# A change to a kernel

A Trainium2 kernel in raw Bass. Each change is traced through the code before it is run; then its result is given, and at the end why.

## The inputs

From the reference program:

~~~python
D_MODEL = 2048
BATCH = 1
SEQ = 256
DEPTH = 1
MIX_WIDTH = D_MODEL
HGRN_HEADS = 8
HGRN_KDIM = 128
HGRN_VDIM = MIX_WIDTH // 2 // HGRN_HEADS
HGRN_CHUNK = 64
ATTN_HEADS = 8
ATTN_HEAD_DIM = MIX_WIDTH // 2 // ATTN_HEADS
IDX_HEADS = 16
IDX_DIM = 64
DSA_TOPK = 256
DSA_QBLOCK = 64
N_MEM = 256
CROSS_HEADS = 4
CROSS_HEAD_DIM = 128
CROSS_WIDTH = CROSS_HEADS * CROSS_HEAD_DIM
D_FF = 4 * D_MODEL
EPS = 1e-6
HG_K = HGRN_HEADS * HGRN_KDIM
HG_V = HGRN_HEADS * HGRN_VDIM
ATT_W = ATTN_HEADS * ATTN_HEAD_DIM
SPLIT_SIZES = (HG_K, HG_K, HG_V, HG_V, ATT_W, ATT_W, ATT_W, IDX_HEADS * IDX_DIM, IDX_DIM, IDX_HEADS)
SPLIT_POINTS = tuple(int(p) for p in np.cumsum(SPLIT_SIZES)[:-1])
IN_WIDTH = int(sum(SPLIT_SIZES))
OUT_WIDTH = HG_V + ATT_W
DEPTH_2 = 2
MEM_LEN = 256
HEAD_DIM = 128
MIX_W = D_MODEL
MEM_HEADS = 4
MEM_W = MEM_HEADS * HEAD_DIM
POOL_W = MIX_W - MEM_W
POOL_WINDOWS = (2, 4, 8, 16)
POOL_GROUPS = len(POOL_WINDOWS)
POOL_GC = POOL_W // POOL_GROUPS
def setup_inputs(seed=0):
    out = dict(first_inputs(seed))
    for name, value in second_inputs(seed + 1).items():
        if name != "x":
            out[name + "_2"] = value
    return out
def setup_inputs(seed=0):
    import zlib
    import numpy as np
    out = dict(_drawn_inputs(seed))
    spreads = {}
    factors = {'hgrn_lb_logits': 8.0,
     'hgrn_onorm': 5.572,
     'attn_qnorm': 8.0,
     'attn_knorm': 8.0,
     'norm_cross': 8.0,
     'mem_norm': 8.0,
     'xq_norm': 8.0,
     'xk_norm': 8.0,
     'norm_mlp': 3.155,
     'norm_g_2': 2.871,
     'mem_norm_g_2': 8.0,
     'a_pool_scale_2': 4.517,
     'kv_norm_g_2': 8.0,
     'cmp_pe_2': 6.907}
    for name, (base, spread) in spreads.items():
        noise = np.random.default_rng([zlib.crc32(name.encode()), seed]).standard_normal(out[name].shape)
        drawn = base * np.exp(spread * noise) if base else spread * noise
        out[name] = __import__('jax').numpy.asarray(drawn.astype(out[name].dtype))
    for name, factor in factors.items():
        out[name] = (out[name] * factor).astype(out[name].dtype)
    return out
~~~

## The kernel

This version passes the check below. Parts that the changes do not touch are left out, as marked.

~~~python
from contextlib import ExitStack
import concourse.bass as bass
from concourse import mybir
F32 = mybir.dt.float32
I32 = mybir.dt.int32
F32R = mybir.dt.float32r
ALU = mybir.AluOpType
ACT = mybir.ActivationFunctionType
AX = mybir.AxisListType.X
P = 128
D = 2048
KT = D // P
T = 256
TH = T // P
HD = 128
FF_PART = 2048
EPS = 1e-6
ATT_SCALE = HD ** -0.5
RING = 4
CHUNK = 2048
UNITS = 4
NEG = -1e30
TAKEN = -3e38
TOPK = 64
IDX_HEADS = 16
IDX_SCALE = IDX_HEADS ** -0.5 * 64 ** -0.5
CMP_LEN, CMP_STRIDE = 32, 16
N_CMP = (T - CMP_LEN) // CMP_STRIDE + 1
ROPE_THETA = 500000.0
ROT = HD // 4
POOL_WINDOWS = (2, 4, 8, 16)
CHUNK_T = 64
LEVELS = (1, 2, 4, 8, 16, 32, 64)
TWO_PI_PARTS = (6.28125, 0.0019354820251464844, -1.7484556025237907e-07)
def spread(ap, dim, count):
    shape = list(ap.shape)
    shape[dim] = count
    return ap.broadcast_to(shape)
class Gemm:
    def __init__(self, b0, blocks, g0, groups, rows, width):
        self.b0, self.blocks, self.g0, self.groups, self.rows, self.width = b0, blocks, g0, groups, rows, width
        self.units = 8 * blocks // groups
    def made(self, n=0):
        return 8 * self.b0 + self.units * (n + 1)
    def unit(self, u):
        half = (self.rows + 1) // 2
        return (0, half) if u % 2 == 0 else (half, self.rows - half)
# ... lines 48 to 64 left out
def build_program(nc, a):
    PLAN = plan_stream()
    ctx = ExitStack()
    with ctx:
        def sb(name, shape, dt=F32):
            return ctx.enter_context(nc.sbuf_tensor(name, shape, dt))
        def sem(name):
            return ctx.enter_context(nc.semaphore(name))
# ... lines 73 to 100 left out
        tok_rstd = sb("tok_rstd", [P, 8])
        kcmpT = sb("kcmpT", [P, 64])
        bank = [ctx.enter_context(nc.psum_tensor(f"bank{i}", [P, 512], F32)) for i in range(8)]
# ... lines 104 to 115 left out
        act_order = sem("act_order")
# ... lines 117 to 120 left out
        rows_turned = sem("rows_turned")
# ... lines 122 to 131 left out
        head_root = sem("head_root")
        head_normed = sem("head_normed")
# ... lines 134 to 172 left out
        G_KV, G_FINAL = slice(0, 16), slice(16, 32)
        G_POOL, G_LB = slice(32, 44), slice(44, 60)
        G_ONORM, G_QN, G_KN, G_XQ, G_XK = 60, 61, 62, 63, 64
        hgrn_v = proj[:, 48:56, :].rearrange("p a t -> p (a t)").rearrange("p (h n) -> p h n", h=TH)
        attn_v = proj[:, 0:8, :].rearrange("p a t -> p (a t)").rearrange("p (h n) -> p h n", h=TH)
        def values_at(tile):
            return proj[:, tile:tile + 4, :].rearrange("p a t -> p (a t)").rearrange("p (h n) -> p h n", h=TH)
        cross_v, mem_v0, sel_v, win_v, mem_v1 = (values_at(t) for t in (12, 52, 12, 20, 60))
        tokens = scratch[:, 0:TH * D].rearrange("p (h n) -> p h n", h=TH)
# ... lines 182 to 201 left out
        def zpe(x, c):
            n = CMP_LEN * 4 * N_CMP
            return x[:, 8 * c:8 * c + 8, :].rearrange("p a t -> p (a t)")[:, 0:n].rearrange("p (l n) -> p l n", l=CMP_LEN)
        ROPE_TURNS = ([(proj[0:ROT, t:t + 2, :], 2, None) for t in (8, 10, 16, 18)]
# ... lines 206 to 210 left out
        MIX_PAIRS, CROSS_PAIRS = range(0, 8), range(8, 12)
        class Item:
            def __init__(self, q, k, v, widths, out, mask=None, gate=None, first=True, last=True):
                self.q, self.k, self.v, self.widths, self.out = q, k, v, widths, out
                self.mask, self.gate, self.first, self.last = mask, gate, first, last
        CAUSAL, FULL, CMP = (P, T), (T, T), (N_CMP, N_CMP)
# ... lines 217 to 220 left out
        DSA = range(0, 8)
# ... lines 222 to 224 left out
        CROSS = range(8, 12)
# ... lines 226 to 244 left out
        NSA = range(16, 52)
# ... lines 246 to 248 left out
        MEM1 = range(52, 56)
        outs_before = [sum(it.last for it in items[:n]) for n in range(len(items) + 1)]
        operands, x_made = [("mix", 4), ("cross_mem", 4), ("mem0", 4), ("mix_y", 4), ("cross", 4),
                            ("mem1", 4), ("cross_y", 1), ("mlp", 4), ("pool", 4), ("pooled", 4), ("pool_y", 4), ("kv", 4),
                            ("blocks", 2), ("nsa", 4), ("nsa_y", 4)], {}
        total = 0
        for name, n in operands:
            x_made[name] = total
            total += n
        def hg_tiles(hg):
            return pair_tile(2 * hg), pair_tile(8 + 2 * hg)
        def pair_tile(n, step=2):
            return proj[:, n:n + step, :].rearrange("p a t -> p (a t)")
        STEPS = len(LEVELS) + 2
        def units_of(*names):
            return [(name, k) for name in names for k in range(8 * PLAN[name].blocks)]
        def side_by_side(units, steps):
            return [units[len(units) * n // steps:len(units) * (n + 1) // steps] for n in range(steps)]
        LEAD = 4
        ROPED = 6
        SILU_STEP = 46
        HGRN_OUT_STEPS, IDX_STEPS = 6, IDX_HEADS
        BESIDE_INDEX = units_of("attn_v")
        BESIDE_MIX_HEADS = units_of("cross_k", "cross_v")
        BESIDE_DSA = units_of("mem_k0", "mem_v0")
        BESIDE_CROSS = units_of("mem_k1", "mem_v1")
        CROSS_HEADS = 8
        TOKENS_FIRST = ("attn_v", "cross_v", "mem_v0", "mem_v1", "nsa_gate")
        NEW_OPERAND = {"cross_k": "cross_mem", "mem_k0": "mem0", "mem_k1": "mem1"}
        BESIDE_NSA = units_of("nsa_zq", "nsa_qm", "nsa_zm")
        def exps_before(hg, s):
            return 2 * (len(LEVELS) + 1) * hg + 2 * min(s, len(LEVELS))
        @block.sync
        def _(sp):
            x_rows = a["x"].rearrange("a (h p) n -> p (a h) n", p=P)
            mem_rows = a["mem"].rearrange("a (h p) n -> p (a h) n", p=P)
            mem2_rows = a["mem_2"].rearrange("a (h p) n -> p (a h) n", p=P)
            sp.dma_start(tokens, x_rows).then_inc(tokens_in, 16)
            row = 0
            def gain(name, rows, view, slot):
                nonlocal row
                sp.dma_start(gain_rows[row:row + rows, slot, :], view).then_inc(gains_in, 16)
                row += rows
# ... lines 292 to 302 left out
            gain("cmp_pe_2", 64, a["cmp_pe_2"].rearrange("i l d -> (i l) d"), 2)
            def stream(name, source, between=None):
                g = PLAN[name]
                def block_of(n, b, more):
                    for j in range(4):
                        need = 8 * b + 2 * j - 2 * RING + 2
                        if need > 0:
                            sp.wait_ge(low_ready, need + more)
                        dst = ring[:, j, 0:g.rows * g.width].rearrange("p (k n) -> p k n", k=g.rows)
                        sp.dma_start(dst, source(n, j)).then_inc(landed[j], 16)
                peel = g.blocks if g.blocks < 3 else int(g.b0 == 0)
                for n in range(peel):
                    if n == 1 and between:
                        between()
                    block_of(n, g.b0 + n, 0)
                if peel < g.blocks:
                    with sp.Fori(0, g.blocks - peel) as i:
                        block_of(i + peel, g.b0 + peel, i * 8)
            def columns(w, col0):
                w3 = w.rearrange("(k p) n -> p k n", p=P)
                return lambda n, j: w3[:, 4 * j:4 * j + 4, bass.ds(n * 512 + col0, 512)]
            w_in = a["w_in"].rearrange("l k n -> (l k) n")
            stream("hgrn_qf", columns(w_in, 0))
# ... lines 326 to 330 left out
            def load_memory():
                sp.wait_ge(hg_done, 4)
                sp.dma_start(tokens, mem_rows).then_inc(tokens_in, 16)
            stream("attn_v", columns(w_in, 6144), load_memory)
            w_mem = a["w_mem_kv_2"].rearrange("l k n -> (l k) n")
            stream("cross_k", columns(a["wk_x"].rearrange("l k n -> (l k) n"), 0))
            stream("cross_v", columns(a["wv_x"].rearrange("l k n -> (l k) n"), 0))
            sp.wait_ge(rows_turned, 16)
            sp.dma_start(tokens, mem2_rows).then_inc(tokens_in, 16)
            stream("mem_k0", columns(w_mem[0:D, :], 0))
            stream("mem_v0", columns(w_mem[0:D, :], 512))
# ... lines 342 to 380 left out
            sp.wait_ge(final_kept, 8)
            sp.dma_start(a["out"].rearrange("a (h p) n -> p (a h) n", p=P), tokens).then_inc(out_stored, 16)
            sp.wait_ge(out_stored, 16)
        @block.gpsimd
        def _(pool):
            count = [0]
            def then(ins):
                count[0] += 1
                ins.then_inc(pool_order, 1)
                pool.wait_ge(pool_order, count[0])
            def select(out, pattern, base, per_row, op=ALU.is_ge, fill=0.0):
                then(pool.affine_select(out=out, in_=out, compare_op=op, fill=fill, base=base,
                                        pattern=pattern, channel_multiplier=per_row))
# ... lines 394 to 420 left out
                def block_of(b, more):
                    for u in range(8):
                        r0, rows = g.unit(u)
                        n = rows * g.width
                        pool.wait_ge(high_ready, 8 * b + u + 1 + more)
                        pool.tensor_tensor(w_low[:, u % UNITS, 0:n], ring[:, u // 2, r0 * g.width:r0 * g.width + n],
                                           w_high[:, u % UNITS, 0:n], ALU.subtract).then_inc(low_ready, 1)
# ... lines 428 to 436 left out
        def _(pe):
            def group_free(g, more=0):
                if g >= 2:
                    pe.wait_ge(evacuated, g - 1 + more)
            def parts(u, g):
                rows = g.unit(u)[1]
                return (w[:, u % UNITS, 0:rows * g.width].rearrange("p (k n) -> p k n", k=rows)
                        for w in (w_high, w_low))
            def accumulate(out, w, x, start, stop, tokens_first=False):
                (wh, wl), (xh, xl) = w, x
                for n, (a_, b_) in enumerate(((wh, xh), (wh, xl), (wl, xh))):
                    lhs, rhs = (b_, a_) if tokens_first else (a_, b_)
                    mm = pe.matmul(out, lhs, rhs, start=start and n == 0, stop=stop and n == 2,
                                   skip_group_check=True)
                return mm
            def features_unit(g, b, u, pair, x, first, of, more=0):
                pe.wait_ge(low_ready, 8 * b + u + 1 + more)
                wh, wl = parts(u, g)
                r0, rows = g.unit(u)
                for k in range(rows):
                    kt = first + r0 + k
                    for f in range(g.width // P):
                        cols = slice(f * P, f * P + P)
                        mm = accumulate(pair[f // 2][:, (f % 2) * T:(f % 2) * T + T],
                                        (wh[:, k, cols], wl[:, k, cols]), x(kt),
                                        start=(kt == 0 and f % 2 == 0), stop=(kt == of - 1))
                mm.then_inc(units_used, 1)
            def tokens_unit(g, b, u, pair, x, first, of, more=0):
                pe.wait_ge(low_ready, 8 * b + u + 1 + more)
                wh, wl = parts(u, g)
                r0, rows = g.unit(u)
                for k in range(rows):
                    kt = first + r0 + k
                    xh, xl = x(kt)
                    for h in range(TH):
                        t = slice(h * P, h * P + P)
                        mm = accumulate(pair[h][:, 0:g.width], (wh[:, k, :], wl[:, k, :]), (xh[:, t], xl[:, t]),
                                        start=(kt == 0), stop=(kt == of - 1), tokens_first=True)
                mm.then_inc(units_used, 1)
            def pair_of(g):
                return bank[2 * (g % 2)], bank[2 * (g % 2) + 1]
            def product(name, unit, x, made=None, ready=x_ready):
                g = PLAN[name]
                def block_of(n, more, more_groups, wait):
                    group_free(g.g0 + n, more_groups)
                    for u in range(8):
                        if wait and u % 2 == 0:
                            pe.wait_ge(ready, made + u // 2 + 1)
                        unit(g, g.b0 + n, u, pair_of(g.g0 + n), x, 4 * (u // 2), KT, more)
# ... lines 486 to 501 left out
            def turn_rows():
                for n in range(KT // 2):
                    m = turned[0]
                    if m >= 3:
                        pe.wait_ge(rows_kept, m - 2)
                    for c in range(2):
                        for h in range(TH):
                            mm = pe.transpose(bank[5 + m % 3][:, c * T + h * P:c * T + h * P + P],
                                              tokens[:, h, (2 * n + c) * P:(2 * n + c) * P + P], ident[:, :])
                    mm.then_inc(rows_turned, 1)
                    turned[0] += 1
# ... lines 513 to 515 left out
            def norm_sum(squares=scratch):
                n = normed[0]
                for c in range(4):
                    pe.wait_ge(norm_squares, 4 * n + c + 1)
                    for k in range(4):
                        kt = 4 * c + k
                        mm = pe.matmul(bank[4][:, 0:T], ones[:, :], squares[:, kt * T:kt * T + T],
                                       start=(kt == 0), stop=(kt == KT - 1))
                mm.then_inc(norm_sums, 1)
                normed[0] += 1
            def head_sum(pairs):
                for n in pairs:
                    pe.wait_ge(head_squares, n + 1)
                    if n >= 2:
                        pe.wait_ge(head_root, n - 1)
                    pe.matmul(bank[4 + n % 2][:, :], ones[:, :], head_sq[:, n % 2, :], start=True, stop=True)\
                      .then_inc(head_sums, 1)
            def scores(n):
                it = items[n]
                if n >= 2:
                    pe.wait_ge(exp_ready, n - 1)
                for h in range(TH):
                    w = it.widths[h]
                    mm = pe.matmul(bank[4 + n % 2][:, h * T:h * T + w], it.q[:, h * P:h * P + P],
                                   it.k[:, 0:w], start=True, stop=True)
                mm.then_inc(scores_ready, 1)
            def turned_col(s, h):
                return P + h * P if s == 0 else (0 if h == 0 else 3 * P)
# ... lines 544 to 575 left out
            def one_unit(name, k):
                g, n, u = PLAN[name], k // 8, k % 8
                if u == 0:
                    group_free(g.g0 + n)
                if name in NEW_OPERAND and u % 2 == 0:
                    pe.wait_ge(x_ready, x_made[NEW_OPERAND[name]] + u // 2 + 1)
                unit = tokens_unit if name in TOKENS_FIRST else features_unit
                unit(g, g.b0 + n, u, pair_of(g.g0 + n), operand, 4 * (u // 2), KT)
            def attend_step(which, n):
                first, end = which[0], which[-1] + 1
                if n < end:
                    scores(n)
                if first <= n - 1 < end:
                    turn_probs(n - 1)
                if first <= n - 2 < end:
                    weigh_values(n - 2)
            def attend(which, units=()):
                for n, beside in enumerate(side_by_side(units, len(which) + 2)):
                    for name, k in beside:
                        one_unit(name, k)
                    if which[0] + n == MEM1[0]:
                        pe.wait_ge(evacuated, PLAN["nsa_qm"].g0 + 1)
                    attend_step(which, which[0] + n)
# ... lines 599 to 645 left out
            def hgrn_sum(m):
                pe.wait_ge(hg_square, m + 1)
                if m:
                    pe.wait_ge(hg_root, m)
                pe.matmul(bank[5][:, :], ones[:, :], hg_osq, start=True, stop=True).then_inc(hg_sum, 1)
            def index_logits(n):
                if n >= 2:
                    pe.wait_ge(idx_relu, n - 1)
                r = slice(64 * (n % 2), 64 * (n % 2) + 64)
                q = proj[:, 40 + n // 2, :]
                pe.matmul(bank[4 + n % 2][:, 0:P], q[r, 0:P], ikT[r, 0:P], start=True, stop=True)
                pe.matmul(bank[4 + n % 2][:, P:P + T], q[r, P:T], ikT[r, :], start=True, stop=True)\
                  .then_inc(idx_logits, 1)
            pe.wait_ge(hg_placed, 4 * STEPS + 1)
            for n, beside in enumerate(side_by_side(BESIDE_INDEX, HGRN_OUT_STEPS + IDX_STEPS)):
                for name, k in beside:
                    one_unit(name, k)
# ... lines 663 to 671 left out
                if n == 6:
                    pe.wait_ge(idx_keys, 2)
                    pe.wait_ge(hg_root, 4)
                if n >= HGRN_OUT_STEPS:
                    index_logits(n - HGRN_OUT_STEPS)
            pe.wait_ge(idx_relu, IDX_HEADS)
            def heads(pairs, units):
                for k, beside in enumerate(side_by_side(units, len(pairs) + 1)):
                    for name, u in beside:
                        one_unit(name, u)
                    if k < len(pairs):
                        head_sum(pairs[k:k + 1])
            def turned_memory(units, scaled):
                pe.wait_ge(rows_scaled, scaled)
                turn_rows()
                for name, u in units[:LEAD]:
                    one_unit(name, u)
                pe.wait_ge(rows_kept, turned[0])
            turned_memory(BESIDE_MIX_HEADS, 1)
            heads(MIX_PAIRS, BESIDE_MIX_HEADS[LEAD:])
            turned_memory(BESIDE_DSA, 2)
            pe.wait_ge(head_normed, 8)
            attend(DSA, BESIDE_DSA[LEAD:])
            product("mix_out", features_unit, operand, made=x_made["mix_y"])
            norm_sum(proj[:, 16:32, :].rearrange("p a t -> p (a t)"))
            product("cross_q", features_unit, operand, made=x_made["cross"])
            turned_memory(BESIDE_CROSS, 2)
            heads(CROSS_PAIRS, BESIDE_CROSS[LEAD:CROSS_HEADS])
            pe.wait_ge(head_normed, 12)
            attend(CROSS, BESIDE_CROSS[CROSS_HEADS:])
            g = PLAN["cross_out"]
            pe.wait_ge(x_ready, x_made["cross_y"] + 1)
            for u in range(8):
                if u % 2 == 0:
                    group_free(g.g0 + u // 2)
                features_unit(g, g.b0, u, pair_of(g.g0 + u // 2), operand, 0, 4)
# ... lines 708 to 717 left out
            for u in range(8):
# ... lines 719 to 722 left out
                features_unit(g, g.b0, u, pair_of(g.g0 + j),
                              lambda kt: (x_high[:, 3 * j + kt, :], x_low[:, 3 * j + kt, :]), 0, 3)
            product("out0", features_unit, operand, made=x_made["pool_y"])
            norm_sum()
# ... lines 727 to 736 left out
            def swap_halves(x, width):
                n = swaps[0]
                if n >= 2:
                    pe.wait_ge(rope_done, n - 1)
                pe.matmul(bank[5 + n % 2][0:ROT, 0:width], swap[:, :], x, start=True, stop=True)\
                  .then_inc(rope_swapped, 1)
                swaps[0] += 1
# ... lines 744 to 785 left out
            for n, (name, k) in enumerate(BESIDE_NSA[:ROPED]):
                one_unit(name, k)
                swap_halves(proj[0:ROT, 24 + 2 * n:26 + 2 * n, :], 2 * T)
            pe.wait_ge(rope_done, len(ROPE_TURNS))
            attend(range(NSA[0], MEM1[-1] + 1), BESIDE_NSA[ROPED:])
            product("out1", features_unit, operand, made=x_made["nsa_y"])
# ... lines 792 to 802 left out
        def _(act):
            count = [0]
            def then(ins):
                count[0] += 1
                ins.then_inc(act_order, 1)
                act.wait_ge(act_order, count[0])
            made = [0]
            gemm_of = {b: g for g in PLAN.values() for b in range(g.b0, g.b0 + g.blocks)}
            last_unit = 8 * len(gemm_of)
            def high_unit(g, b, u, more=0):
                r0, rows = g.unit(u)
                n = rows * g.width
                if u % 2 == 0:
                    act.wait_ge(landed[u // 2], 16 * (b + 1) + 2 * more)
                if 8 * b + u >= UNITS:
                    act.wait_ge(units_used, 8 * b + u + 1 - UNITS + more)
                act.activation(w_high[:, u % UNITS, 0:n], ring[:, u // 2, r0 * g.width:r0 * g.width + n], ACT.Copy)\
                   .then_inc(high_ready, 1)
            def high(count):
                for k in range(made[0], min(made[0] + count, last_unit)):
                    high_unit(gemm_of[k // 8], k // 8, k % 8)
                made[0] += count
            def high_parts(name):
                g = PLAN[name]
                turns = g.blocks - 1
                if turns >= 3:
                    with act.Fori(0, turns) as i:
                        for u in range(4, 12):
                            high_unit(g, g.b0 + u // 8, u % 8, i * 8)
                    made[0] += 8 * turns
                else:
                    high(8 * turns)
                high(8)
            normed = [0]
            def inverse_root(out, mean_of, n):
                then(act.activation(out, mean_of, ACT.Ln, scale=1.0 / n, bias=eps_col[:, 0:1]))
                return act.activation(out, out, ACT.Exp, scale=-0.5)
            def norm_squares_and_root(name=None, squares=scratch):
                n = normed[0]
                for c in range(4):
                    if name:
                        act.wait_ge(evacuated, PLAN[name].g0 + c + 1)
                    act.activation(squares[:, c * 1024:c * 1024 + 1024],
                                   hT[:, 4 * c:4 * c + 4, :].rearrange("p a t -> p (a t)"), ACT.Square)\
                       .then_inc(norm_squares, 1)
                act.wait_ge(norm_sums, n + 1)
                inverse_root(rstd[:, 0, 0:T], bank[4][:, 0:T], D).then_inc(norm_root, 1)
                normed[0] += 1
            def row_squares(n):
                act.wait_ge(tokens_in, 16 * (n + 2))
                then(act.activation(pair_tile(40, 8), tokens[:, 0, :], ACT.Square, accum_out=tok_rstd[:, 0:1]))
                act.activation(pair_tile(40, 8), tokens[:, 1, :], ACT.Square,
                               accum_out=tok_rstd[:, 1:2]).then_inc(rows_squared, 1)
                act.wait_ge(rows_squared, 2 * n + 1)
                act.activation(tok_rstd[:, 2:4], tok_rstd[:, 0:2], ACT.Sqrt, scale=1.0 / D, bias=eps_col[:, 0:1])\
                   .then_inc(rows_squared, 1)
            def heads(pairs, units):
                first, end = pairs[0], pairs[-1] + 1
                for k, beside in enumerate(side_by_side(units, len(pairs) + 1)):
                    n, m = first + k, first + k - 1
                    high(len(beside))
                    if n < end:
                        if n >= 2:
                            act.wait_ge(head_sums, n - 1)
                        act.activation(head_sq[:, n % 2, :], pair_tile(norm_pairs[n][0]), ACT.Square)\
                           .then_inc(head_squares, 1)
                    if m >= first:
                        act.wait_ge(head_sums, m + 1)
                        if m >= 2:
                            act.wait_ge(head_normed, m - 1)
                        inverse_root(rstd[:, m % 2, :], bank[4 + m % 2][:, :], HD).then_inc(head_root, 1)
            def exps(n):
                it = items[n]
                act.wait_ge(max_ready, n + 1)
                if n >= 2:
                    act.wait_ge(probs_turned, n - 1)
                for h in range(TH):
                    w = it.widths[h]
                    src = bank[4 + n % 2][:, h * T:h * T + w] if it.mask is None else masked_scores[:, n % 2, h, 0:w]
                    last = act.activation(probs[:, n % 2, h, 0:w], src, ACT.Exp, scale=ATT_SCALE,
                                          bias=stats[:, n % 2, 2 + h:3 + h], accum_out=stats[:, n % 2, 4 + h:5 + h])
                last.then_inc(exp_ready, 1)
            def keep_turned(n):
                it = items[n]
                act.wait_ge(probs_turned, n + 1)
                if n >= 2:
                    act.wait_ge(values_summed, n - 1)
                r = N_CMP if it.widths == CMP else P
                c = slice(P, 3 * P) if it.widths == CMP else (slice(P, 4 * P) if it.widths == CAUSAL else slice(0, 4 * P))
                act.activation(probsT[0:r, n % 2, c], bank[6][0:r, c], ACT.Copy).then_inc(turned_kept, 1)
            def attend(which, units=()):
                first, end = which[0], which[-1] + 1
                for k, beside in enumerate(side_by_side(units, len(which) + 2)):
                    n = first + k
                    high(len(beside))
                    if n < end:
                        exps(n)
                    if first < n <= end:
                        keep_turned(n - 1)
                    if n == SILU_STEP:
                        act.wait_ge(evacuated, PLAN["nsa_qm"].g0)
                        for t in (36, 40, 44):
                            act.activation(pair_tile(t, 4), pair_tile(t, 4), ACT.Silu).then_inc(silu_ready, 1)
            high(UNITS)
            act.wait_ge(rows_kept, 8)
# ... lines 908 to 913 left out
            for hg in range(4):
# ... lines 915 to 920 left out
                for s in range(STEPS):
                    if s != len(LEVELS):
                        act.wait_ge(hg_exp, exps_before(hg, s) + 1)
                        act.activation(hg_decay, hg_decay, ACT.Exp).then_inc(hg_exp, 1)
# ... lines 925 to 928 left out
            for t in (16, 20):
                act.activation(pair_tile(t, 4), pair_tile(t, 4), ACT.Silu).then_inc(hg_act, 1)
            def hgrn_square(m):
                act.wait_ge(hg_out, m + 1)
                if m:
                    act.wait_ge(hg_sum, m)
                act.activation(hg_osq, bank[6 + m % 2][:, :], ACT.Square).then_inc(hg_square, 1)
            def hgrn_root(m):
                act.wait_ge(hg_sum, m + 1)
                if m:
                    act.wait_ge(hg_done, m)
                inverse_root(rstd[:, 0, :], bank[5][:, :], HD).then_inc(hg_root, 1)
            for n, beside in enumerate(side_by_side(BESIDE_INDEX, HGRN_OUT_STEPS + IDX_STEPS)):
                high(len(beside))
                if 1 <= n <= 4:
                    hgrn_root(n - 1)
                if n < 4:
                    hgrn_square(n)
                if n >= HGRN_OUT_STEPS:
                    m = n - HGRN_OUT_STEPS
                    act.wait_ge(idx_logits, m + 1)
                    if m >= 2:
                        act.wait_ge(idx_added, m - 1)
                    act.activation(idx_relus[:, m % 2, :], bank[4 + m % 2][:, 0:3 * P], ACT.Relu).then_inc(idx_relu, 1)
            row_squares(0)
            high(LEAD)
            heads(MIX_PAIRS, BESIDE_MIX_HEADS[LEAD:])
            row_squares(1)
            high(LEAD)
            attend(DSA, BESIDE_DSA[LEAD:])
            high_parts("mix_out")
            norm_squares_and_root("mix_out", pair_tile(16, 16))
            high_parts("cross_q")
            high(LEAD)
            act.wait_ge(evacuated, PLAN["mem_k1"].g0)
            heads(CROSS_PAIRS, BESIDE_CROSS[LEAD:CROSS_HEADS])
            attend(CROSS, BESIDE_CROSS[CROSS_HEADS:])
            high_parts("cross_out")
            norm_squares_and_root("cross_out")
            for part in range(4):
                high_parts(f"up{part}")
                high_parts(f"down{part}")
            norm_squares_and_root("down3")
            high_parts("pool_in")
            act.wait_ge(evacuated, PLAN["pool_qm"].g0)
            for t in (12, 16, 20):
                act.activation(pair_tile(t, 4), pair_tile(t, 4), ACT.Silu).then_inc(silu_ready, 1)
            high_parts("pool_qm")
            attend(MEM0, units_of("pool_zm"))
            act.wait_ge(evacuated, PLAN["pool_mix"].g0)
            act.activation(pair_tile(28, 4), pair_tile(28, 4), ACT.Silu).then_inc(silu_ready, 1)
            high_parts("pool_mix")
            high_parts("out0")
# ... lines 982 to 1004 left out
            act.wait_ge(evacuated, PLAN["out1"].g0)
            act.activation(pair_tile(52, 4), pair_tile(52, 4), ACT.Silu).then_inc(silu_ready, 1)
            high_parts("out1")
            norm_squares_and_root("out1")
        @block.vector
        def _(dve):
            count = [0]
            def then(ins):
                count[0] += 1
                ins.then_inc(dve_order, 1)
                dve.wait_ge(dve_order, count[0])
            def read_out(g, q, i, dst):
                n = g.g0 + q
                dve.wait_ge(units_used, i * (2 * g.units) + g.made(q))
                for c in range(2):
                    last = dve.tensor_copy(dst(i * 2 + q, c), bank[2 * (n % 2) + c][:, :])
                last.then_inc(evacuated, 1)
            def keep(name, dst):
                g = PLAN[name]
                if g.groups < 4:
                    for n in range(g.groups):
                        read_out(g, n, 0, dst)
                else:
                    with dve.Fori(0, g.groups // 2) as i:
                        for q in range(2):
                            read_out(g, q, i, dst)
            def tiles(t0):
                return lambda n, c: proj[:, bass.ds(n * 4 + (t0 + 2 * c), 2), :].rearrange("p a t -> p (a t)")
            def rows(v):
                return lambda n, c: v[:, c, bass.ds(n * 512, 512)]
            def residual(name):
                g = PLAN[name]
                dve.wait_ge(evacuated, g.g0)
                with dve.Fori(0, 2) as i:
                    for q in range(2):
                        n = g.g0 + q
                        dve.wait_ge(units_used, i * (2 * g.units) + g.made(q))
                        for c in range(2):
                            h = hT[:, bass.ds(i * 8 + (4 * q + 2 * c), 2), :].rearrange("p a t -> p (a t)")
                            last = dve.tensor_tensor(h, bank[2 * (n % 2) + c][:, :], h, ALU.add)
                        last.then_inc(evacuated, 1)
            def flat(x, t, n):
                return x[:, t:t + n, :].rearrange("p a t -> p (a t)")
            def split(src, high, low):
                then(dve.tensor_copy(high, src))
                return dve.tensor_tensor(low, src, high, ALU.subtract)
            def split_gated(name, c0, runs):
                for c, (t, z, silus) in enumerate(runs):
                    dve.wait_ge(silu_ready, silus)
                    y = pair_tile(t, 4)
                    then(dve.tensor_tensor(y, y, pair_tile(z, 4), ALU.mult))
                    split(y, flat(x_high, 4 * (c0 + c), 4), flat(x_low, 4 * (c0 + c), 4)).then_inc(x_ready, 1)
            def split_tiles(name, sources, n=4):
                for c, t in enumerate(sources):
                    split(pair_tile(t, n), flat(x_high, n * c, n), flat(x_low, n * c, n)).then_inc(x_ready, 1)
            normed = [0]
            kept_rstd = pair_tile(40, 1)
            def normed_tile(out, kt, slot, cols, scale):
                return dve.scalar_tensor_tensor(out=out, in0=hT[:, kt, :],
                                                scalar=gains[:, slot, cols.start + kt:cols.start + kt + 1],
                                                in1=scale, op0=ALU.mult, op1=ALU.mult)
            def norm(name, slot, cols, again=False):
# ... lines 1067 to 1080 left out
                dve.wait_ge(x_ready, x_made[name] + 4)
            def scale_rows(n):
                dve.wait_ge(rows_squared, 2 * n + 2)
                then(dve.reciprocal(tok_rstd[:, 4:6], tok_rstd[:, 2:4]))
                for h in range(TH):
                    last = dve.tensor_scalar(tokens[:, h, :], tokens[:, h, :], tok_rstd[:, 4 + h:5 + h], None, ALU.mult)
                last.then_inc(rows_scaled, 1)
            turned = [0]
            def keep_rows():
                for n in range(KT // 2):
                    m = turned[0]
                    dve.wait_ge(rows_turned, m + 1)
                    dve.tensor_copy(flat(hT, 2 * n, 2), bank[5 + m % 3][:, :]).then_inc(rows_kept, 1)
                    turned[0] += 1
            def operand_rows(name, cols):
                for n in range(KT // 2):
                    m = turned[0]
                    dve.wait_ge(rows_turned, m + 1)
                    srcs = [(2 * n + c, bank[5 + m % 3][:, c * T:c * T + T],
                             gains[:, 0, cols.start + 2 * n + c:cols.start + 2 * n + c + 1]) for c in range(2)]
                    for t, src, gain in srcs:
                        last = dve.tensor_scalar(x_high[:, t, :], src, gain, None, ALU.mult)
                    then(last)
                    for t, src, gain in srcs:
                        last = dve.scalar_tensor_tensor(out=x_low[:, t, :], in0=src, scalar=gain, in1=x_high[:, t, :],
                                                        op0=ALU.mult, op1=ALU.subtract)
                    last.then_inc(rows_kept, 1)
                    turned[0] += 1
                    if n % 2:
                        dve.wait_ge(rows_kept, turned[0])
                        dve.sem_inc(x_ready, 1)
            def read_out_ended(beside, places):
                for name, u in beside:
                    if u % 8 == 7:
                        read_out(PLAN[name], u // 8, 0, places[name])
            def heads(pairs, units, places, between=()):
                for k, beside in enumerate(side_by_side(units, len(pairs) + 1)):
                    read_out_ended(beside, places)
                    if k:
                        n = pairs[0] + k - 1
                        t, col = norm_pairs[n]
                        dve.wait_ge(head_root, n + 1)
                        dve.scalar_tensor_tensor(out=pair_tile(t), in0=pair_tile(t), scalar=gains[:, 1, col:col + 1],
                                                 in1=rstd[:, n % 2, :], op0=ALU.mult, op1=ALU.mult)\
                           .then_inc(head_normed, 1)
                    for work in between[len(between) * k // (len(pairs) + 1):len(between) * (k + 1) // (len(pairs) + 1)]:
                        work()
            def maxima(n):
                it = items[n]
                st = stats[:, n % 2, :]
                dve.wait_ge(scores_ready, n + 1)
                if n >= 2:
                    dve.wait_ge(exp_ready, n - 1)
                s = bank[4 + n % 2][:, :].rearrange("p (h s) -> p h s", h=TH)
                if it.mask is None:
                    last = dve.tensor_reduce(st[:, 0:2], s, AX, ALU.max)
                else:
                    for h in range(TH):
                        w = it.widths[h]
                        last = dve.tensor_tensor_reduce(masked_scores[:, n % 2, h, 0:w], s[:, h, 0:w],
                                                        it.mask[:, h, 0:w], 1.0, -3.4e38, ALU.add, ALU.max,
                                                        st[:, h:h + 1])
                then(last)
                dve.tensor_scalar(st[:, 2:4], st[:, 0:2], NEG / 8, -ATT_SCALE, ALU.max, ALU.mult)\
                   .then_inc(max_ready, 1)
# ... lines 1146 to 1161 left out
            def keep_out(n):
                it = items[n]
                if not it.last:
                    return
                o = bank[7][:, 0:T]
                dve.wait_ge(values_summed, n + 1)
                dve.tensor_copy(it.out, o).then_inc(out_kept, 1)
            def attend(which, units=(), places=None):
                first, end = which[0], which[-1] + 1
                for k, beside in enumerate(side_by_side(units, len(which) + 2)):
                    n = first + k
                    read_out_ended(beside, places)
                    if first <= n - 1 < end:
                        normalise(n - 1)
                    if n < end:
                        maxima(n)
                    if first <= n - 2 < end:
                        keep_out(n - 2)
                dve.wait_ge(out_kept, outs_before[end])
# ... lines 1181 to 1215 left out
            for hg in range(4):
# ... lines 1217 to 1230 left out
                for s in range(STEPS):
# ... lines 1232 to 1265 left out
                    else:
                        halves = lambda x: x.rearrange("p (h c t) -> p h c t", h=2, c=2)
                        dve.tensor_tensor(halves(hg_keys)[:, :, 0, :], halves(fs)[:, :, 0, :],
                                          halves(hg_decay)[:, :, 0, :], ALU.mult)
# ... lines 1270 to 1288 left out
            def hgrn_output(m):
                if m:
                    dve.wait_ge(hg_done, m)
                dve.wait_ge(hg_root, m + 1)
                then(dve.scalar_tensor_tensor(out=hg_tmp, in0=bank[6 + m % 2][:, :],
                                              scalar=gains[:, 1, G_ONORM:G_ONORM + 1], in1=rstd[:, 0, :],
                                              op0=ALU.mult, op1=ALU.mult))
                dve.tensor_tensor(pair_tile(16 + 2 * m), hg_tmp, pair_tile(16 + 2 * m), ALU.mult).then_inc(hg_done, 1)
            both = [(0, slice(0, P), P), (1, slice(P, P + T), T)]
            def add_index_head(n):
                dve.wait_ge(idx_relu, n + 1)
                if n:
                    dve.wait_ge(idx_added, n)
                for h, c, w in both:
                    acc, r, wt = idx_score[:, h, 0:w], idx_relus[:, n % 2, c], idx_w[:, h, n:n + 1]
                    if n == 0:
                        last = dve.tensor_scalar(acc, r, wt, None, ALU.mult)
                    else:
                        last = dve.scalar_tensor_tensor(out=acc, in0=r, scalar=wt, in1=acc, op0=ALU.mult, op1=ALU.add)
                last.then_inc(idx_added, 1)
            for n, beside in enumerate(side_by_side(BESIDE_INDEX, HGRN_OUT_STEPS + IDX_STEPS)):
                read_out_ended(beside, {"attn_v": rows(attn_v)})
                if 1 <= n <= 4:
                    hgrn_output(n - 1)
                if n == 5:
                    dve.wait_ge(idx_turned, 1)
                    dve.tensor_copy(ikT[0:64, :], bank[4][0:64, 0:T])
                    dve.tensor_copy(ikT[64:128, :], bank[4][0:64, 0:T]).then_inc(idx_keys, 1)
                if n >= HGRN_OUT_STEPS:
                    add_index_head(n - HGRN_OUT_STEPS)
            dve.wait_ge(idx_added, IDX_HEADS)
            def mask_works(h, w):
                acc, bias = idx_score[:, h, 0:w], sel_bias[:, h, 0:w]
                def start():
                    then(dve.tensor_tensor(acc, acc, causal[:, h, 0:w], ALU.add))
                def eight_best():
                    then(dve.max(best[:, h, :], acc))
                    then(dve.match_replace(acc, best[:, h, :], acc, TAKEN))
                def end():
                    then(dve.tensor_scalar(bias, acc, TAKEN / 2, NEG, ALU.is_gt, ALU.mult))
                    then(dve.tensor_tensor(bias, bias, causal[:, h, 0:w], ALU.min))
                return [start] + [eight_best] * (TOPK // 8) + [end]
            scale_rows(0)
            operand_rows("cross_mem", G_MEM)
            heads(MIX_PAIRS, BESIDE_MIX_HEADS[LEAD:], {"cross_k": tiles(8), "cross_v": rows(cross_v)},
                  [work for h, _, w in both for work in mask_works(h, w)])
            scale_rows(1)
            operand_rows("mem0", G_M2A)
            attend(DSA, BESIDE_DSA[LEAD:], {"mem_k0": tiles(48), "mem_v0": rows(mem_v0)})
            split_tiles("mix_y", (16, 20, 24, 28))
            residual("mix_out")
            norm("cross", 0, G_CROSS)
            keep("cross_q", tiles(16))
            operand_rows("mem1", G_M2B)
            places = {"mem_k1": tiles(56), "mem_v1": rows(mem_v1)}
            heads(CROSS_PAIRS, BESIDE_CROSS[LEAD:CROSS_HEADS], places)
            attend(CROSS, BESIDE_CROSS[CROSS_HEADS:], places)
            split_tiles("cross_y", (28,))
            residual("cross_out")
            norm("mlp", 0, G_MLP)
            squares = heads_scratch[:, 0:1024]
            dve.sem_inc(hidden_ready, 1)
            for part in range(4):
                g = PLAN[f"up{part}"]
                with dve.Fori(0, 2) as i:
                    for q in range(2):
                        n = g.g0 + q
                        dve.wait_ge(hidden_ready, i * 2 + (4 * part + q + 1))
                        dve.wait_ge(units_used, i * (2 * g.units) + g.made(q))
                        for c in range(2):
                            last = dve.tensor_scalar(squares[:, c * 512:c * 512 + 512], bank[2 * (n % 2) + c][:, :],
# ... lines 1360 to 1374 left out
            for n, win in enumerate(POOL_WINDOWS):
                then(dve.tensor_scalar(pair_tile(44 + n, 1), count_t, float(win), None, ALU.min))
                then(dve.reciprocal(pair_tile(44 + n, 1), pair_tile(44 + n, 1)))
            keep("pool_in", tiles(0))
            dve.wait_ge(evacuated, PLAN["pool_qm"].g0)
# ... lines 1380 to 1495 left out
            for n in range(8):
                h, c = n % 2, n // 2
                dve.wait_ge(final_turned, n + 1)
                dve.tensor_copy(tokens[:, h, c * 512:c * 512 + 512], bank[5 + n % 2][:, :]).then_inc(final_kept, 1)
_INS = ['x', 'mem', 'norm_mix', 'w_in', 'hgrn_lb_logits', 'hgrn_onorm', 'attn_qnorm', 'attn_knorm', 'w_out',
        'norm_cross', 'mem_norm', 'wq_x', 'wk_x', 'wv_x', 'wo_x', 'xq_norm', 'xk_norm', 'norm_mlp', 'w_up',
# ... lines 1502 to 1504 left out
def kernel(**inputs):
# ... lines 1506 to 1510 left out
    for name in _INS:
        arr = np.ascontiguousarray(inputs[name])
        arrays[f"in_{name}"] = arr
        args[name] = nc.dram_tensor(f"in_{name}", arr.shape, mybir.dt.from_np(arr.dtype), kind="ExternalInput").ap()
    args["out"] = nc.dram_tensor("out", (1, T, D), F32, kind="ExternalOutput").ap()
# ... lines 1516 to 1519 left out
~~~

## The check

Each version is built for the chip and then run in the instruction-level simulator with its race detector on. The run must end, and the outputs must be finite and agree with the reference within bounds. A version can fail by a data race, a semaphore race, a deadlock, NaN or inf, wrong values, a read of memory that it has not written, or a refusal by the build. The simulator fills memory that was never written with NaN and refuses most reads of bytes that still belong to an earlier tile. The race detector takes semaphore waits and drains, with what follows from them, as order. Queue order serves between TensorE's matmuls and transposes, except in the row-tile case below; on another engine it does not order a compute instruction's write after an earlier compute instruction's read, whatever the distance. It also counts as data races, when nothing orders them, two engines on one PSUM bank and 32-partition quadrant, reads included; two matmuls from different row tiles of one tiling mode into one bank and quadrant; and two Pool instructions in which different Q7 cores both read or both write the same 16 partitions, the cores being counted from each operand's start partition. A wait on an engine's compute instruction covers its earlier compute instructions. Most reads of SBUF or PSUM bytes last written under another tensor's name are refused, padding included.

## Change 1, to the kernel above

~~~diff
--- before.py
+++ after.py
@@ -265,6 +265,7 @@
         def side_by_side(units, steps):
             return [units[len(units) * n // steps:len(units) * (n + 1) // steps] for n in range(steps)]
         LEAD = 4
+        IDX_ROWS_STEP, ROWS_STEP = 9, 5
         ROPED = 6
         SILU_STEP = 46
         HGRN_OUT_STEPS, IDX_STEPS = 6, IDX_HEADS
@@ -850,13 +851,13 @@
                 normed[0] += 1
             def row_squares(n):
                 act.wait_ge(tokens_in, 16 * (n + 2))
-                then(act.activation(pair_tile(40, 8), tokens[:, 0, :], ACT.Square, accum_out=tok_rstd[:, 0:1]))
-                act.activation(pair_tile(40, 8), tokens[:, 1, :], ACT.Square,
+                then(act.activation(pair_tile(48, 8), tokens[:, 0, :], ACT.Square, accum_out=tok_rstd[:, 0:1]))
+                act.activation(pair_tile(48, 8), tokens[:, 1, :], ACT.Square,
                                accum_out=tok_rstd[:, 1:2]).then_inc(rows_squared, 1)
                 act.wait_ge(rows_squared, 2 * n + 1)
                 act.activation(tok_rstd[:, 2:4], tok_rstd[:, 0:2], ACT.Sqrt, scale=1.0 / D, bias=eps_col[:, 0:1])\
                    .then_inc(rows_squared, 1)
-            def heads(pairs, units):
+            def heads(pairs, units, also={}):
                 first, end = pairs[0], pairs[-1] + 1
                 for k, beside in enumerate(side_by_side(units, len(pairs) + 1)):
                     n, m = first + k, first + k - 1
@@ -871,6 +872,8 @@
                         if m >= 2:
                             act.wait_ge(head_normed, m - 1)
                         inverse_root(rstd[:, m % 2, :], bank[4 + m % 2][:, :], HD).then_inc(head_root, 1)
+                    if k in also:
+                        also[k]()
             def exps(n):
                 it = items[n]
                 act.wait_ge(max_ready, n + 1)
@@ -946,14 +949,14 @@
                     hgrn_square(n)
                 if n >= HGRN_OUT_STEPS:
                     m = n - HGRN_OUT_STEPS
+                    if m == IDX_ROWS_STEP:
+                        row_squares(0)
                     act.wait_ge(idx_logits, m + 1)
                     if m >= 2:
                         act.wait_ge(idx_added, m - 1)
                     act.activation(idx_relus[:, m % 2, :], bank[4 + m % 2][:, 0:3 * P], ACT.Relu).then_inc(idx_relu, 1)
-            row_squares(0)
             high(LEAD)
-            heads(MIX_PAIRS, BESIDE_MIX_HEADS[LEAD:])
-            row_squares(1)
+            heads(MIX_PAIRS, BESIDE_MIX_HEADS[LEAD:], {ROWS_STEP: lambda: row_squares(1)})
             high(LEAD)
             attend(DSA, BESIDE_DSA[LEAD:])
             high_parts("mix_out")
@@ -1113,7 +1116,7 @@
                 for name, u in beside:
                     if u % 8 == 7:
                         read_out(PLAN[name], u // 8, 0, places[name])
-            def heads(pairs, units, places, between=()):
+            def heads(pairs, units, places, between=(), also={}):
                 for k, beside in enumerate(side_by_side(units, len(pairs) + 1)):
                     read_out_ended(beside, places)
                     if k:
@@ -1125,6 +1128,8 @@
                            .then_inc(head_normed, 1)
                     for work in between[len(between) * k // (len(pairs) + 1):len(between) * (k + 1) // (len(pairs) + 1)]:
                         work()
+                    if k in also:
+                        also[k]()
             def maxima(n):
                 it = items[n]
                 st = stats[:, n % 2, :]
@@ -1316,6 +1321,8 @@
                     dve.tensor_copy(ikT[64:128, :], bank[4][0:64, 0:T]).then_inc(idx_keys, 1)
                 if n >= HGRN_OUT_STEPS:
                     add_index_head(n - HGRN_OUT_STEPS)
+                if n == HGRN_OUT_STEPS + IDX_ROWS_STEP + 2:
+                    scale_rows(0)
             dve.wait_ge(idx_added, IDX_HEADS)
             def mask_works(h, w):
                 acc, bias = idx_score[:, h, 0:w], sel_bias[:, h, 0:w]
@@ -1328,11 +1335,9 @@
                     then(dve.tensor_scalar(bias, acc, TAKEN / 2, NEG, ALU.is_gt, ALU.mult))
                     then(dve.tensor_tensor(bias, bias, causal[:, h, 0:w], ALU.min))
                 return [start] + [eight_best] * (TOPK // 8) + [end]
-            scale_rows(0)
             operand_rows("cross_mem", G_MEM)
             heads(MIX_PAIRS, BESIDE_MIX_HEADS[LEAD:], {"cross_k": tiles(8), "cross_v": rows(cross_v)},
-                  [work for h, _, w in both for work in mask_works(h, w)])
-            scale_rows(1)
+                  [work for h, _, w in both for work in mask_works(h, w)], {ROWS_STEP + 1: lambda: scale_rows(1)})
             operand_rows("mem0", G_M2A)
             attend(DSA, BESIDE_DSA[LEAD:], {"mem_k0": tiles(48), "mem_v0": rows(mem_v0)})
             split_tiles("mix_y", (16, 20, 24, 28))
~~~

### Trace

1. The diff, hunk by hunk.
 - Constants `IDX_ROWS_STEP, ROWS_STEP = 9, 5`.
 - ACT `row_squares`: the discarded squares go to proj tiles 48..55 instead of 40..47. `tok_rstd`, `tokens`, `rows_squared` and `tokens_in` stay as they were.
 - ACT `heads` gains `also`, run at the end of step k.
 - ACT index loop: `row_squares(0)` moves to m == 9, before the wait for logits 10. `row_squares(1)` moves into MIX heads at k = 5.
 - DVE `heads` gains `also`.
 - DVE index loop: `scale_rows(0)` at n == 17. `scale_rows(1)` at k = 6 of MIX heads. Both old calls are removed.

2. Why the tiles moved: at m = 9 PE still reads `proj[:, 40 + n // 2, :]` for n = 9..15, which is tiles 44..47. The old destination would have clobbered index queries. The new one, 48..55, is the range of `hgrn_v = proj[:, 48:56, :]`, and later of `mem_k0` (tiles 48..51) and `mem_v0` (52..55). Two questions follow: is `hgrn_v` dead, and do the memory writes come later in proven order?

3. Is `hgrn_v` dead at m = 9? Its consumers are the HGRN matmuls (hgrn_step and hgrn_out are partly left out). PE passes `pe.wait_ge(hg_root, 4)` at n = 6, before any `index_logits`. `hg_root` 4 follows `hg_sum` 4, then `hg_square` 4, then `hg_out` 4, so the outputs were complete. ACT at m = 8 has waited `idx_logits` ≥ 9, and a wait on a PE instruction covers its earlier ones. For DVE, the same step waited `idx_added` ≥ 7, which covers DVE's earlier writes of those tiles. The printed accesses are therefore ordered before the ACT write.

4. Could another live buffer alias tiles 48..55? The views in lines 182 to 201 are left out. `sel_bias` and `causal` are live during DSA, when `mem_k0` and `mem_v0` land in 48..55, so they cannot sit there. `idx_score` and `idx_relus` have no printed placement. No printed line puts them in proj, and nothing is inferred from that.

5. Is `tokens` loaded when ACT reads it at index step 15? `row_squares(0)` waits `tokens_in` ≥ 32. SP's second load is in `load_memory`, run between blocks 0 and 1 of attn_v (1024 columns, 2 blocks, so peel = 2), after `hg_done` ≥ 4. DVE gives the fourth `hg_done` in `hgrn_output(3)` at n = 4, which needs `hg_root` 4, issued by ACT at n = 4. ACT has passed that by n = 15. Nothing in the chain needs a later ACT instruction, so this wait ends.

6. DVE `scale_rows(0)` at n = 17 comes after `add_index_head(11)`, which needs relu 12, and ACT issues that after `row_squares(0)`. It waits `rows_squared` ≥ 2: the second square gives 1, the Sqrt gives 2. ACT waits on DVE through `idx_added` ≥ m-1. At m = 12 that is 11, reached at DVE n = 16; at m = 13 it is 12, given at n = 17 before `scale_rows`. At m = 14 it is 13, given at n = 18, after `scale_rows`, whose own wait was met long before. There is no cycle.

7. Writes to `tokens` by `scale_rows(0)`: ACT's reads precede `rows_squared` 2, and the DMA precedes those through `tokens_in`. The x transposes that read the old tokens came before the DMA, as already ordered. PE's next reads follow `pe.wait_ge(rows_scaled, 1)`. Ordered.

8. `row_squares(1)` at ACT k = 5 waits `tokens_in` ≥ 48. SP issues that load only after streaming cross_k and cross_v, one block of 512 columns each, and after `rows_turned` ≥ 16. Could SP be stuck behind work that ACT has not done? The last cross_v transfer, j = 3, needs `low_ready` ≥ 8b + 6 - 8 + 2 = 8b, meaning all 8 cross_k units lowered. ACT's high count past the start of cross_k is 4 (the initial UNITS) + 4 (`high(LEAD)`) = 8 before heads, and the 12 beside units over 9 steps have boundaries 0,1,2,4,5,6,8, so it is 16 at the end of k = 5's `high`. The last four high units wait on `units_used` up to cross unit 12, and PE has 4 + 8 = 12 issued by its own k = 5. The printed Pool loop waits on `high_ready` (low_parts is partly left out). `rows_turned` 16 is made in PE's `turn_rows`, before its heads. The load is reachable.

9. PE during that block: its k = 5 is `head_sum(5)`, needing `head_squares` 6, issued by ACT at k = 5 before `also`, and `head_root` 4, issued at ACT k = 4. Units for PE k = 5 need low units that ACT has already made high. Even if PE stalls at k = 6, nothing ACT awaits lies beyond it.

10. DVE `scale_rows(1)` at k = 6: before it, DVE waits `head_root` ≥ 6, made by ACT at k = 6 after `row_squares(1)`. It then waits `rows_squared` ≥ 4. ACT at k = 6 needs `head_normed` ≥ 4, given at DVE k = 4; at k = 7 it needs 5, and at k = 8 it needs 6, given at DVE k = 6 ahead of `also`. The order is acyclic.

11. Hazards on `tok_rstd` within ACT: `row_squares(1)` rewrites columns 0:2, which the first Sqrt read, and tiles 48..55. In between lie the `then` waits of `inverse_root` at k = 1..5, whose completion covers the earlier ACT instructions. Column 2:4 was read by DVE's first reciprocal. `tokens_in` 48 rests on `rows_turned` 16, hence `rows_scaled` 1, hence that reciprocal. Column 4:6 is rewritten by DVE after many `dve_order` waits. All are closed.

12. Memory writes into 48..55: `read_out` of mem_k0 and mem_v0 runs in DVE's DSA `attend`, after the `rows_squared` ≥ 4 wait, which covers both squares of `row_squares(1)`. During MIX heads, cross_k and cross_v go to tiles 8..15. `norm_pairs` is not printed, but PE's next use of the mem tiles is after that read-out.

13. Second `tokens` scaling versus other readers: PE's first-memory transposes are complete at `rows_turned` 16, and the next turn waits `rows_scaled` 2. The mask works interleaved at k = 6 touch `idx_score` and `best`; `tokens` was already open to the DMA in that period. The in-place writes meet no printed reader.

14. Semaphores: `rows_squared` is raised by ACT alone, in order 1, 2, 3, 4. `rows_scaled` is raised by DVE alone. The third token load cannot confuse the wait for 32, since it depends on the first scaling. Lambdas run at k = 5 and 6 of 0..8, once each; CROSS heads pass no `also`. The operands are SBUF fp32 with unchanged shapes, legal for both engines.

15. Weighing: no printed line gives a race, a cycle or a wrong value. The riskiest new access is the ACT write of tiles 48..55 at m = 9 over `hgrn_v`. It is closed by ACT's `idx_logits` wait for 9 together with PE's `pe.wait_ge(hg_root, 4)`. The remaining doubt is an unseen alias of those tiles. The forecast is a pass.

Verdict before the run: it passes the check (chance of passing: 87 in 100).

### Result

The version failed with a data race.

~~~text
PsumBankConflict: PSUM bank conflict (core 0): Activation READ(bank5) and the earlier PE WRITE(bank5) both use PSUM bank 5, partitions 0-31, and nothing orders them: the earlier instruction is PE instruction #3373 and engine Activation is only synchronized with PE instructions through #3361.
Prior Instruction I-4615 :  PE Matmult out=[dt.float32@bank5_set+384:[[512, 128], [1, 128]]] in=[dt.float32@ident_set:[[128, 128], [1, 128]], dt.float32@scratch_set+2688:[[6144, 128], [1, 128]]] start_tensor_calc=True stop_tensor_calc=True is_transpose=True tile_size=(128, 128) tile_position=(0, 0)  update:S[rows_turned]++1
Current Instruction I-19375 : ACT Activation wait:S[head_normed]>=6 out=[dt.float32@rstd_set+512:[[1024, 128], [1, 512]]] in=[dt.float32@bank5_set:[[512, 128], [1, 512]], dt.float32@eps_col_set:[[4, 128], [1, 1]], 0.0078125, 0] func=ActivationFunctionType.Ln  update:S[act_order]++1
~~~

## Trying a fix

The Activation read of bank5 waiting `head_normed` >= 6 is the `Ln` of `inverse_root` for pair m = 7. The PE write, #3373, starts at column 384 from scratch column 2688 = 2048 + 5 * 128, so h = 1, n = 2, c = 1: turn m = 18 on bank 5 + 18 % 3. Activation knows PE through #3361; twelve transposes, turns 16 to 18, follow. These turns ask `rows_kept` for at most 16, already given. Formerly `scale_rows(1)` followed DVE's wait for `head_root` 8; the line with `{ROWS_STEP + 1: lambda: scale_rows(1)}` raises `rows_scaled` 2 after only `head_root` 6. PE needs `head_root` 8 before turning. Waiting there keeps both moved computations; a later scaling would undo one. First-memory turns already follow `idx_relu` 16.

~~~diff
--- before.py
+++ after.py
@@ -691,4 +691,5 @@
             turned_memory(BESIDE_MIX_HEADS, 1)
             heads(MIX_PAIRS, BESIDE_MIX_HEADS[LEAD:])
+            pe.wait_ge(head_root, 8)
             turned_memory(BESIDE_DSA, 2)
             pe.wait_ge(head_normed, 8)
~~~

`head_root` 8 comes from the `Exp` after the `Ln` that reads bank 5 for pair 7, so turn 18 follows that read. ACT can reach it: its last high units need `units_used` through the 16 cross units, and PE has issued these and `head_sum(7)` before the wait. DVE supplies `head_normed` 6 independently of the turns. What remains is an unseen alias of tiles 48..55, which would show later as wrong values; that weighs lightly. Chance of passing: 88 in 100.

The patched version passed the check.

The run confirms that the wait for `head_root` 8 cures the race without a deadlock and that no other fault showed behind it; the patched version was not run on a chip. Turns 16 and 17, into banks 6 and 7, now wait too, though turn 18 is the first into bank 5. The same wait inside `turn_rows`, before that turn, would leave those two without it; that form was not run.

## Why change 1 failed

The deciding rule, in the check, is that two engines may not be in one bank and quadrant, reads included, when nothing orders them; the Trainium skill's PSUM page says that they may not be there at once. Before the change, `rows_scaled` 2 implied the read was done: ACT's last root also preceded `row_squares(1)`. A run on a chip could be harmed: accesses may collide, and even without overlap the `Ln` can read transposed rows where the head sums were (not run).

The trace in hindsight. Step 13 stopped short. It says, rightly, "the next turn waits `rows_scaled` 2" but tests that wait only for `tokens`; no step asked which PSUM banks `turn_rows` writes or who still reads them. The trace assumed that moving the scaling freed only SBUF work, and never listed what `rows_scaled` 2 used to imply.

The printed code showed it: `bank[5 + m % 3]` in `turn_rows`, `bank[4 + m % 2]` in ACT's heads, and no `head_root` wait beyond 6 in PE's `head_sum(7)`.

Step 15's "no printed line gives a race" is therefore false, and its riskiest access was the wrong one. The counts in steps 6, 8 and 10 hold, and the patched version passes with both moves in place.

To carry over. When a signal is raised earlier, list every access, read or write, that its old position had shown finished, and check what the waiting engine touches next, PSUM banks and quadrants included, against those accesses, not only the buffer the signal is named for.
